# A change to a kernel

A Trainium2 kernel in raw Bass. Each change is traced through the code before it is run; then its result is given, and at the end why.

## The inputs

From the reference program:

~~~python
D_MODEL = 1024
BATCH = 1
SEQ = 512
DEPTH = 1
CHUNK = 64
QBLK = 128
N_HEADS_A = 4
HEAD_DIM_A = 64
V_DIM_A = 2 * HEAD_DIM_A
ATTN_WIDTH = N_HEADS_A * V_DIM_A
CONV_WIDTH = D_MODEL // 2
CONV_K = 31
N_REL_BUCKETS = 32
REL_MAX_DIST = 128
N_GROUPS = 8
EXPERTS_PER_GROUP = 8
N_EXPERTS = N_GROUPS * EXPERTS_PER_GROUP
TOP_K = 2
D_EXPERT = D_MODEL // 2
MOE_BLK = 128
EPS = 1e-6
Q_COLS = N_HEADS_A * 2 * HEAD_DIM_A
K_COLS = N_HEADS_A * 2 * HEAD_DIM_A
V_COLS = ATTN_WIDTH
GLU_COLS = 2 * CONV_WIDTH
GATE_COLS = 2 * D_MODEL
IN_COLS = Q_COLS + K_COLS + V_COLS + GLU_COLS + GATE_COLS
kernel_name = "hybrid_diffattn_conformer_hmoe_block"
_drawn_inputs = setup_inputs
def setup_inputs(seed: int = 0) -> dict:
    key = jax.random.key(seed)
    ks = jax.random.split(key, 26)
    def nrm(k, shape, scale):
        return jax.random.normal(k, shape, jnp.float32) * scale
    L, D = DEPTH, D_MODEL
    return {
        "x": nrm(ks[0], (BATCH, SEQ, D), 1.0),
        "w_in": nrm(ks[1], (L, D, IN_COLS), D ** -0.5),
        "lambda_q1": nrm(ks[2], (L, HEAD_DIM_A), 0.1),
        "lambda_k1": nrm(ks[3], (L, HEAD_DIM_A), 0.1),
        "lambda_q2": nrm(ks[4], (L, HEAD_DIM_A), 0.1),
        "lambda_k2": nrm(ks[5], (L, HEAD_DIM_A), 0.1),
        "g_subln": 1.0 + nrm(ks[6], (L, V_DIM_A), 0.02),
        "rel_bias": nrm(ks[7], (N_REL_BUCKETS, N_HEADS_A), 0.2),
        "w_attn_up": nrm(ks[8], (L, ATTN_WIDTH, D), ATTN_WIDTH ** -0.5),
        "w_dw": nrm(ks[9], (L, CONV_K, CONV_WIDTH), CONV_K ** -0.5),
        "b_dw": nrm(ks[10], (L, CONV_WIDTH), 0.02),
        "g_conv_ln": 1.0 + nrm(ks[11], (L, CONV_WIDTH), 0.02),
        "b_conv_ln": nrm(ks[12], (L, CONV_WIDTH), 0.02),
        "w_conv_pw2": nrm(ks[13], (L, CONV_WIDTH, D), CONV_WIDTH ** -0.5),
        "b_conv_pw2": nrm(ks[14], (L, D), 0.02),
        "w_out": nrm(ks[15], (L, D, D), D ** -0.5),
        "g_mix": 1.0 + nrm(ks[16], (L, D), 0.02),
        "g_ffn": 1.0 + nrm(ks[17], (L, D), 0.02),
        "w_router_group": nrm(ks[18], (L, D, N_GROUPS), D ** -0.5),
        "b_router_group": nrm(ks[19], (L, N_GROUPS), 0.01),
        "w_router_expert": nrm(ks[20], (L, D, N_EXPERTS), D ** -0.5),
        "b_router_expert": nrm(ks[21], (L, N_EXPERTS), 0.01),
        "w_exp_gate": nrm(ks[22], (L, N_EXPERTS, D, D_EXPERT), D ** -0.5),
        "w_exp_up": nrm(ks[23], (L, N_EXPERTS, D, D_EXPERT), D ** -0.5),
        "w_exp_down": nrm(ks[24], (L, N_EXPERTS, D_EXPERT, D), D_EXPERT ** -0.5),
        "g_final": 1.0 + nrm(ks[25], (D,), 0.02),
    }
def setup_inputs(seed=0):
    import zlib
    import numpy as np
    out = dict(_drawn_inputs(seed))
    spreads = {}
    factors = {'g_subln': 10.534,
     'g_conv_ln': 13.082,
     'b_conv_ln': 13.62,
     'b_conv_pw2': 10.194,
     'b_router_group': 25.118,
     'b_router_expert': 30.363,
     'g_final': 7.924,
     'lambda_k2': 2.728,
     'g_ffn': 5.582}
    for name, (base, spread) in spreads.items():
        noise = np.random.default_rng([zlib.crc32(name.encode()), seed]).standard_normal(out[name].shape)
        drawn = base * np.exp(spread * noise) if base else spread * noise
        out[name] = __import__('jax').numpy.asarray(drawn.astype(out[name].dtype))
    for name, factor in factors.items():
        out[name] = (out[name] * factor).astype(out[name].dtype)
    return out
~~~

## The kernel

This version passes the check below. Parts that the changes do not touch are left out, as marked.

~~~python
import math
from contextlib import ExitStack
import numpy as np
import concourse.bass as bass
from concourse import mybir
F32 = mybir.dt.float32
I32 = mybir.dt.int32
U32 = mybir.dt.uint32
F32R = mybir.dt.float32r
ALU = mybir.AluOpType
ACT = mybir.ActivationFunctionType
X = mybir.AxisListType.X
P = 128
SEQ, D = 512, 1024
T = SEQ // P
KD = D // P
# ... lines 17 to 22 left out
BUCKETS, MAX_DIST = 32, 128
GROUPS, EPG = 8, 8
NE = GROUPS * EPG
DE = 512
BLK = 64
# ... lines 28 to 33 stand in the diff
EPS = 1e-6
LAM_INIT = 0.8 - 0.6 * math.exp(0.0)
NEG = -3.0e38
# ... lines 37 to 41 left out
VEC, NVEC = {}, 0
for _n, _r in VEC_ROWS:
    VEC[_n] = NVEC
# ... lines 45 to 52 stand in the diff
def constants():
    c = np.zeros((P, NCONST), np.float32)
    def put(name, value):
        a, w = CONST[name]
        value = np.asarray(value, np.float32)
        c[:value.shape[0], a:a + w] = value
    p = np.arange(P)[:, None]
    put("ident", np.eye(P))
    put("flip", np.eye(P)[::-1])
# ... lines 62 to 68 stand in the diff
    put("half", p // BLK - 1)
    put("ahead", p < AHEAD)
    put("ahead_slot", np.tile(BLK * np.arange(AHEAD), (P, 1)))
    put("mask", np.where(np.arange(P)[None] // CHUNK > p // CHUNK, NEG, 0.0))
    rel = np.arange(5 * P) - (SEQ - 1)
    n = np.abs(rel)
    exact = BUCKETS // 4
    nf = np.maximum(n, 1).astype(np.float32)
    large = exact + (np.log(nf / np.float32(exact)) / np.float32(math.log(MAX_DIST / exact))
                     * np.float32(exact)).astype(np.int32)
    bucket = np.where(rel > 0, BUCKETS // 2, 0) + np.where(n < exact, n, np.minimum(large, 2 * exact - 1))
    put("bucket", np.arange(BUCKETS)[:, None] == bucket[None])
# ... lines 81 to 105 left out
CHUNKS = ["glu_b", "glu_a", "q", "k", "v", "g0", "g1", "g2", "g3", "pw2", "up", "o0"]
# ... lines 107 to 109 left out
PLACE = {"glu_b": 0, "glu_a": 1, "q": 0, "k": 1, "v": 0, "g0": 1, "g1": 0, "g2": 1, "g3": 0,
# ... lines 111 to 125 left out
        for _ in range(n):
# ... lines 127 to 136 left out
def block_kernel(nc, a, out):
# ... lines 138 to 140 left out
    bias_dram = nc.dram_tensor("bias_rows", [HEADS, 5 * P], F32, kind="Internal").ap()
    with ExitStack() as ctx:
        def sb(name, shape, dt=F32):
            return ctx.enter_context(nc.sbuf_tensor("sb_" + name, shape, dt))
# ... lines 145 to 148 left out
        def ps(name, shape):
            return ctx.enter_context(nc.psum_tensor("ps_" + name, shape, F32))
        def sem(name):
            return ctx.enter_context(nc.semaphore(name))
        consts = sb("consts", [P, NCONST])
# ... lines 154 to 178 left out
        def const(name, rows=P):
            at, w = CONST[name]
            return consts[0:rows, at:at + w]
        ident = const("ident")
# ... lines 183 to 210 left out
        def out_high(half, c, n=1):
# ... lines 212 to 231 left out
        def temp(*shape, rows=P):
            n = math.prod(shape)
            place = spare
            assert place[1] + n <= 7168
            view = place[0][0:rows, place[1]:place[1] + n]
            place[1] += n
            if len(shape) == 2:
                view = view.rearrange("p (a b) -> p a b", b=shape[1])
            if len(shape) == 3:
                view = view.rearrange("p (a b c) -> p a b c", b=shape[1], c=shape[2])
            if len(shape) == 4:
                view = view.rearrange("p (a b c d) -> p a b c d", b=shape[1], c=shape[2], d=shape[3])
            return view
        at_row, ge = temp(2 * T, P), temp(2 * T, MAXB + 1)
        in_block, at_pos = temp(2 * T, MAXB), temp(2 * T, BLK)
        hot_e, hot_sum = temp(2, T, NE), temp(T, NE)
        logits, sel, rank = temp(T, GROUPS + NE), temp(T, GROUPS, EPG), temp(T, NE)
        g_e, hot_g, hot_1, hot_2, le = (temp(T, EPG) for _ in range(5))
        gbest, code, m1, m2, d_e, gden, eden = (temp(T) for _ in range(7))
        eblk_b, table_m = temp(P, rows=NE), temp(MAXB, rows=NE)
        ecount, eblk, eend, ecmp = temp(1, rows=NE), temp(1, rows=NE), temp(1, rows=NE), temp(SEQ // BLK, rows=NE)
        over_64, extra = temp(T, AHEAD), temp(AHEAD)
# ... lines 254 to 259 stand in the diff
        ps_t = ps("aT", [P, 512])
        ps_o = ps("o", [P, 512])
        ps_oT = ps("oT", [P, 512])
        e1_inverse = ps_s[:, 0, 0:1]
        ln_rstd = ps_oT
        conv_sum = [ps_s[:, 0, :], ps_s[:, 1, :], ps_t[:, :], ps_o[:, :]]
        ps_gu, ps_rows, ps_hTb = bank
        ps_actT = ps_t
# ... lines 268 to 275 left out
        link_v = sem("link_v")
# ... lines 277 to 305 left out
        in_w = [sem(f"in_w{i}") for i in range(3)]
        in_w1 = [sem(f"in_w1_{i}") for i in range(3)]
        place_free = sem("place_free")
        gu_used, down_used = sem("gu_used"), sem("down_used")
        hot_b, rows_done, rows_ready = sem("hot_b"), sem("rows_done"), sem("rows_ready")
        hTb_done, hTb_ready = sem("hTb_done"), sem("hTb_ready")
        gsig_ready, act_ready = sem("gsig_ready"), sem("act_ready")
        actT_done, actT_ready = sem("actT_done"), sem("actT_ready")
        y_free, y_ready, idx_ready = sem("y_free"), sem("y_ready"), sem("idx_ready")
# ... lines 315 to 320 stand in the diff
        z_ready, z_sq, z_rms, fin_ready, out_done = sem("z_ready"), sem("z_sq"), sem("z_rms"), sem("fin_ready"), sem("out_done")
        col = [0]
        def cols(n):
            col[0] += n
            assert col[0] <= 512
            return small[:, col[0] - n:col[0]]
        ssq, rms, rstd = cols(T), cols(T), cols(T)
        lam_dot, lam_e, neg_lam, gsub = cols(2), cols(2), cols(1), cols(1)
        nmax, esum, eratio = cols(4), cols(2 * HEADS * T), cols(2)
        osq, orms, orstd, esum_rec = cols(HEADS * T), cols(HEADS * T), cols(HEADS * T), cols(HEADS * T)
        ssq2, rms2, rstd2 = cols(T), cols(T), cols(T)
        ssq3, rms3, rstd3 = cols(T), cols(T), cols(T)
        wts = cols(2 * T)
        dest, cdest = cols(2 * T), cols(2 * T)
# ... lines 335 to 340 stand in the diff
        osq_junk = sb("osq_junk", [P, 2, P])
        sq2 = sb("sq2", [P, 2, SEQ])
        ln = sb("ln", [P, SEQ])
# ... lines 344 to 366 left out
        def chunk_ready(eng, name):
            before = [c for c in CHUNKS[:CHUNKS.index(name)] if PLACE[c] == PLACE[name]]
            eng.wait_ge(in_ring[PLACE[name]], 16 * (len(before) + 1))
# ... lines 370 to 378 left out
        block = ctx.enter_context(nc.Block())
        @block.sync
        def _(sp):
            for t in range(T):
                sp.dma_start(x[:, t, :], ap("x")[0, t * P:(t + 1) * P, :]).then_inc(in_x[t], 16)
            at = 0
            for name, rows in VEC_ROWS:
                src = {"g_mix": "g_mix", "b_pw2": "b_conv_pw2", "b_dw": "b_dw", "g_ln": "g_conv_ln",
                       "b_ln": "b_conv_ln", "g_sub": "g_subln"}[name]
                sp.dma_start(rows29[at:at + rows, :], ap(src)[0].rearrange("(r p) -> r p", p=P)).then_inc(in_small, 16)
                at += rows
            sp.dma_start(taps_row[:, :], ap("w_dw")[0]).then_inc(in_small, 16)
            sp.dma_start(rb_sb[:, :], ap("rel_bias")).then_inc(in_small, 16)
            for n, name in enumerate(CHUNKS):
                before = [c for c in CHUNKS[:n] if PLACE[c] == PLACE[name]]
# ... lines 394 to 397 left out
                if name in ("up", "pw2"):
                    src = ap("w_attn_up" if name == "up" else "w_conv_pw2")[0].rearrange("(c p) n -> p c n", p=P)
                    sp.dma_start(chunk(name), src).then_inc(in_ring[PLACE[name]], 16)
                else:
                    sp.dma_start(chunk(name), chunk_src[name]).then_inc(in_ring[PLACE[name]], 16)
                if name == "glu_b":
                    sp.dma_start(consts[:, P:], ap("consts")[:, P:]).then_inc(in_const2, 16)
                    for j, lam in enumerate(("lambda_q1", "lambda_k1", "lambda_q2", "lambda_k2")):
                        sp.dma_start(lam_in[:, j, :], ap(lam)[0].partition_broadcast(P)).then_inc(in_bcast, 16)
                if name == "q":
                    sp.dma_start(g_ffn[:, :], ap("g_ffn")[0].partition_broadcast(P)).then_inc(in_router, 16)
                    sp.dma_start(b_r[:, 0:GROUPS], ap("b_router_group")[0].partition_broadcast(P)).then_inc(in_router, 16)
                    sp.dma_start(b_r[:, GROUPS:], ap("b_router_expert")[0].partition_broadcast(P)).then_inc(in_router, 16)
# ... lines 411 to 417 left out
            def load_third(b, i, e, landed):
                dst = weights[:, place(b, 2 * i, 2), :, :]
                if i < 2:
                    sp.dma_start(dst.rearrange("p a c n -> p (a c n)"),
                                 (wg, wu)[i][e].rearrange("e p n -> (e p) n")).then_inc(landed[i], 16)
                else:
                    sp.dma_start(dst.rearrange("p a c n -> p a (c n)"),
                                 wd[e].rearrange("e p h n -> (e p) h n")).then_inc(landed[i], 16)
            sp.wait_ge(scores_done, STEPS)
            sp.dma_start(w_o1, w_out[:, :, NW:D]).then_inc(in_o1, 16)
            zero, one = slice(0, 1), slice(1, 2)
            tile_ready(sp, *LAST_TILE["pw2"])
            for t in range(T):
                sp.dma_start(x[:, t, :], ap("x")[0, t * P:(t + 1) * P, :]).then_inc(in_x[t], 16)
            load_third(1, 1, one, in_w1)
            tile_ready(sp, *LAST_TILE["up"])
            load_third(1, 2, one, in_w1)
            tile_ready(sp, "out", 2 * T - 1)
            for i in range(3):
                load_third(0, i, zero, in_w)
# ... lines 438 to 457 stand in the diff
                    .then_inc(in_y[t], 16)
            for t in range(T):
                sp.wait_ge(fin_ready, t + 1)
                sp.dma_start(out[0, t * P:(t + 1) * P, :], x[:, t, :]).then_inc(out_done, 16)
            sp.wait_ge(out_done, 16 * T)
        @block.gpsimd
        def _(pool):
            pool.memset(pad[:, :, 0:TAPS - 1], 0.0).then_inc(pad_zero, 1)
            pool.memset(hTs[:, 2 * SEQ * KD:], 0.0).then_inc(pad_zero, 1)
            pool.memset(tick[:, 0:2], 0.0).then_inc(tick_set, 1)
            pool.wait_ge(tick_set, 1)
            def split(n):
# ... lines 470 to 479 left out
                pool.tensor_tensor(w_low[name][:, :, j * P:(j + 1) * P], raw, high.bitcast(F32), ALU.subtract).then_inc(w_split, 1)
            for n in range(len(PIECES)):
# ... lines 482 to 485 left out
                if n == 3:
                    pool.wait_ge(bias_out, 16)
                    for h in range(HEADS):
                        row = bias_dram[h, 0:SEQ]
# ... lines 490 to 492 left out
            def u_part(c):
                pool.wait_ge(u_high, c + 1)
                pool.tensor_tensor(u_lo[:, c, :], conv[:, c, :], u_hi[:, c, :].bitcast(F32), ALU.subtract).then_inc(u_low, 1)
            def wide_part(name, j, high, n, low):
                pool.wait_ge(high, n)
                at = slice(j * P, (j + 1) * P)
                pool.tensor_tensor(wide_low[name][:, :, at], chunk(name)[:, :, at], wide_high[name][:, :, at].bitcast(F32),
                                   ALU.subtract).then_inc(low, 1)
            def out_part(q):
                half, c = q // 4, q % 4 * 2
                pool.wait_ge(out_w_high, q + 1)
                pool.tensor_tensor(out_low(half)[:, c:c + 2, :], out_weights(half)[:, c:c + 2, :],
                                   out_high(half, c, 2).bitcast(F32), ALU.subtract).then_inc(out_w_low, 1)
# ... lines 506 to 520 left out
            def scatter(b, parity):
                pool.wait_ge(y_ready, b + 1)
                pool.wait_ge(idx_ready, b + 1)
                pool.wait_ge(tick_set, b + 1)
                pool.tensor_tensor(tick[:, 1:2], tick[:, 0:1], tick[:, 0:1], ALU.mult).then_inc(tick_set, 1)
                pool.indirect_dma_start(
                    out=y_dram, out_offset=bass.IndirectOffsetOnAxis(ap=idx[:, parity:parity + 1], axis=0),
                    in_=y_sb[:, parity, :], in_offset=None, bounds_check=4 * SEQ - 1,
                    oob_is_err=False).then_inc(y_out[parity], 16)
            def release(b, parity, count):
                pool.wait_ge(y_out[parity], 16 * count)
                if not (isinstance(b, int) and b == 0):
                    pool.wait_ge(y_free, b)
                pool.tensor_tensor(tick[:, 2:3], tick[:, 0:1], tick[:, 0:1], ALU.mult).then_inc(y_free, 1)
# ... lines 535 to 549 stand in the diff
            def link(ins):
                n_link[0] += 1
                ins.then_inc(link_s, 1)
                act_e.wait_ge(link_s, n_link[0])
            act_e.dma_start(consts[:, 0:P], ap("consts")[:, 0:P]).then_inc(in_const, 16)
# ... lines 555 to 620 left out
            def copy_aT(s):
# ... lines 622 to 625 left out
                act_e.activation(aT[:, s % 2, 0:n], ps_t[:, 0:n], ACT.Copy).then_inc(aT_ready, 1)
# ... lines 627 to 732 left out
            def block_scalar(b):
                act_e.wait_ge(gu_used, 2 * b + 2)
# ... lines 735 to 738 left out
                act_e.wait_ge(down_used, b + 1)
                if not isinstance(b, int):
                    act_e.wait_ge(y_free, b - 1)
                act_e.activation(y_sb[:, of_parity(b), :].rearrange("p a s -> p (a s)"), ps_y, ACT.Copy)\
# ... lines 743 to 751 stand in the diff
                act_e.activation(h2[:, t, :], x[:, t, :], ACT.Square, scale=D ** -0.5,
                                 accum_out=ssq3[:, t:t + 1]).then_inc(z_sq, 1)
                act_e.wait_ge(z_sq, t + 1)
                act_e.activation(rms3[:, t:t + 1], ssq3[:, t:t + 1], ACT.Sqrt, bias=eps_col).then_inc(z_rms, 1)
        @block.vector
        def _(dve):
            n_link = [0]
            def link(ins):
                n_link[0] += 1
                ins.then_inc(link_v, 1)
                dve.wait_ge(link_v, n_link[0])
            dve.memset(small[:, 511:512], EPS).then_inc(eps_set, 1)
            def square_x(t):
                dve.wait_ge(in_x[t], 16)
                dve.tensor_tensor_reduce(out=xn[:, t, :], in0=x[:, t, :], in1=x[:, t, :], scale=1.0 / D, scalar=0.0,
                                         op0=ALU.mult, op1=ALU.add, accum_out=ssq[:, t:t + 1]).then_inc(x_sq, 1)
# ... lines 768 to 782 left out
            for c in range(KD):
                dve.wait_ge(hT_high, c + 1)
                dve.scalar_tensor_tensor(out=hT_low[:, c, :], in0=bank_of("xT", c)[:, :],
                                         scalar=vec[:, VEC["g_mix"] + c:VEC["g_mix"] + c + 1], in1=hT[:, c, :].bitcast(F32),
                                         op0=ALU.mult, op1=ALU.subtract).then_inc(copied("xT", c), 1)
# ... lines 788 to 792 left out
            def conv_products(group):
                for k, c in group:
                    if k:
                        dst = conv[:, c, :] if k == TAPS - 1 else conv_sum[c]
                        dve.wait_ge(conv_step, CONV_AT[k - 1, c] + 1)
                        dve.scalar_tensor_tensor(out=dst, in0=pad[:, c, k:k + SEQ], scalar=taps[:, c, k:k + 1],
                                                 in1=conv_sum[c], op0=ALU.mult, op1=ALU.add).then_inc(conv_step, 1)
# ... lines 800 to 817 left out
                dve.tensor_tensor(strip[:, h, 3 * P:4 * P], dst[:, 3 * P:4 * P], const("mask"), ALU.add)\
# ... lines 819 to 834 left out
            def combine(s):
# ... lines 836 to 843 left out
                dve.scalar_tensor_tensor(out=a_sb[:, b, 0:n], in0=ps_s[:, 1, 0:n], scalar=eratio[:, b:b + 1],
                                         in1=e_sb[:, b, 0:n], op0=ALU.mult, op1=ALU.add).then_inc(a_ready, 1)
# ... lines 846 to 863 left out
            for s in range(STEPS):
                add_bias(s)
                combine(s)
                if s == 6:
                    tile_ready(dve, "mean", 0)
                    for c in range(KC):
                        dve.scalar_tensor_tensor(out=conv[:, c, :], in0=bank_of("mean", 0)[:, :], scalar=-1.0 / CW,
                                                 in1=conv[:, c, :], op0=ALU.mult, op1=ALU.add).then_inc(xc_ready, 1)
                    dve.wait_ge(xc_ready, KC)
                    dve.engine_nop().then_inc(copied("mean", 0), 1)
# ... lines 874 to 881 left out
            def gate_conv(m):
                dve.wait_ge(gate_ready, 2 * m + 1)
                tile_ready(dve, "yc", m)
                dve.scalar_tensor_tensor(out=gates[:, m + KD, :], in0=bank_of("yc", m)[:, :],
                                         scalar=vec[:, VEC["b_pw2"] + m:VEC["b_pw2"] + m + 1],
                                         in1=gates[:, m + KD, :], op0=ALU.add, op1=ALU.mult).then_inc(copied("yc", m), 1)
            def gate_attn(m):
# ... lines 889 to 893 left out
                dve.tensor_tensor(ya, ya, gates[:, m + KD, :], ALU.add).then_inc(merged, 1)
# ... lines 895 to 942 left out
            lane8 = const("lane8").unsqueeze(1).to_broadcast([P, T, EPG])
            first_max(logits[:, :, 0:GROUPS], gbest, code, hot_g)
            dve.tensor_tensor(g_e, logits[:, :, 0:GROUPS], over(gbest, EPG), ALU.subtract).then_inc(g_exp_in, 1)
# ... lines 946 to 952 left out
            dve.tensor_tensor(d_e, m2, m1, ALU.subtract).then_inc(e_exp_in, 1)
            for k, hot in enumerate((hot_1, hot_2)):
                link(dve.tensor_tensor(hot_e[:, k].rearrange("p t (g j) -> p t g j", g=GROUPS), group_hot,
                                       hot.unsqueeze(2).to_broadcast([P, T, GROUPS, EPG]), ALU.mult))
            dve.tensor_tensor(hot_sum, hot_e[:, 0], hot_e[:, 1], ALU.add).then_inc(hot_ready, 1)
            pos8 = const("pos").unsqueeze(1).to_broadcast([P, 2 * T, BLK])
            pos4 = const("pos").unsqueeze(1).to_broadcast([P, T, BLK])
            ranks = ps_o[:, 0:T * NE].rearrange("p (t e) -> p t e", t=T)
            dve.wait_ge(count_done, 1)
            link(dve.tensor_copy(ecount, ps_t[0:NE, 0:1]))
            link(dve.tensor_scalar(ecmp, const("block", NE)[:, 0:SEQ // BLK], float(BLK), ecount, ALU.mult, ALU.is_lt))
            link(dve.tensor_reduce(eblk, ecmp, X, ALU.add))
            link(dve.tensor_scalar(eblk, eblk, const("ahead", NE), 0.0, ALU.subtract, ALU.max))
            dve.tensor_scalar(eblk_b, const("ones", NE), eblk, None, ALU.mult).then_inc(nblk_ready, 1)
            dve.wait_ge(rank_done, 1)
            link(dve.tensor_tensor(onehot, over(ranks[:, :, 0], BLK), pos4, ALU.is_equal))
            dve.tensor_tensor(onehot, onehot, over(hot_sum[:, :, 0], BLK), ALU.mult).then_inc(hot_b, 1)
# ... lines 970 to 976 stand in the diff
            dve.engine_nop().then_inc(listed, 1)
            link(dve.scalar_tensor_tensor(out=extra, in0=first_slot[:, 0:AHEAD], scalar=-float(BLK),
                                          in1=const("ahead_slot"), op0=ALU.add, op1=ALU.subtract))
            link(dve.tensor_copy(first_slot[:, 0:AHEAD], const("ahead_slot")))
            link(dve.scalar_tensor_tensor(out=over_64, in0=ranks[:, :, 0:AHEAD], scalar=float(BLK),
                                          in1=extra.unsqueeze(1).to_broadcast([P, T, AHEAD]),
                                          op0=ALU.is_ge, op1=ALU.mult))
            link(dve.tensor_tensor(rank, ranks, first_slot.unsqueeze(1).to_broadcast([P, T, NE]), ALU.add))
            link(dve.tensor_tensor(rank[:, :, 0:AHEAD], rank[:, :, 0:AHEAD], over_64, ALU.add))
            for k in range(2):
                link(dve.tensor_tensor(hot_c, hot_e[:, k], rank, ALU.mult))
                link(dve.tensor_reduce(slot_of.rearrange("p (t k) -> p t k", k=2)[:, :, k], hot_c, X, ALU.add))
            dve.tensor_scalar(dest, slot_of, -float(BLK), None, ALU.add).then_inc(loop_v, 2)
            def sorted_places():
                link(dve.tensor_scalar(ecap, const("ahead", NE), float(BLK), ecount, ALU.mult, ALU.min))
                link(dve.tensor_tensor(erest, ecount, ecap, ALU.subtract))
                dve.tensor_scalar(erest_b, const("ones", NE), erest, None, ALU.mult).then_inc(rest_ready, 1)
                dve.wait_ge(rest_done, 1)
                link(dve.tensor_copy(cstart, ps_oT[:, 0:NE]))
                link(dve.tensor_scalar(cstart[:, 0:AHEAD], cstart[:, 0:AHEAD], -float(BLK) - STATIC, None, ALU.add))
                link(dve.tensor_scalar(over_c, ranks[:, :, 0:AHEAD], float(BLK), STATIC, ALU.is_ge, ALU.mult))
                link(dve.tensor_tensor(crank, ranks, cstart.unsqueeze(1).to_broadcast([P, T, NE]), ALU.add))
                link(dve.tensor_tensor(crank[:, :, 0:AHEAD], crank[:, :, 0:AHEAD], over_c, ALU.add))
                for k in range(2):
                    link(dve.tensor_tensor(hot_c, hot_e[:, k], crank, ALU.mult))
                    ins = dve.tensor_reduce(cdest.rearrange("p (t k) -> p t k", k=2)[:, :, k], hot_c, X, ALU.add)
                    if k == 0:
                        link(ins)
                    else:
# ... lines 1006 to 1019 stand in the diff
                link(dve.scalar_tensor_tensor(out=dpos, in0=dblk, scalar=-float(BLK), in1=slot_of,
                                              op0=ALU.mult, op1=ALU.add))
                link(dve.tensor_scalar(dpos, dpos, float(BLK), None, ALU.add))
                link(dve.tensor_tensor(in_block, ge[:, :, 0:MAXB], ge[:, :, 1:MAXB + 1], ALU.subtract))
                link(dve.tensor_tensor(at_pos, over(dpos, BLK), pos8, ALU.is_equal))
                link(dve.tensor_tensor(at_row[:, :, 0:BLK], at_pos, over(const("row"), BLK), ALU.mult))
                dve.tensor_copy(at_row[:, :, BLK:P], at_row[:, :, 0:BLK]).then_inc(slots_in, 1)
            def take_slots():
                dve.wait_ge(slots_done, 1)
                link(dve.tensor_scalar(slots[:, :], ps_slots[:, 0:MAXB], 0.0, FAR, ALU.is_equal, ALU.mult))
                link(dve.scalar_tensor_tensor(out=slots[:, :], in0=ps_slots[:, 0:MAXB], scalar=const("half"),
                                              in1=slots[:, :], op0=ALU.add, op1=ALU.add))
# ... lines 1032 to 1041 left out
            def block_onehot():
# ... lines 1043 to 1045 left out
                dve.tensor_tensor(onehot, onehot2[:, :, 0, :], onehot2[:, :, 1, :], ALU.add).then_inc(hot_b, 1)
            def next_onehot(before, after):
                dve.wait_ge(loop_v, before)
                dve.tensor_tensor(hot_k, over(cdest, BLK), pos8, ALU.is_equal).then_inc(loop_v, 1)
                dve.wait_ge(loop_v, after)
                dve.tensor_scalar(cdest, cdest, -float(BLK), None, ALU.add).then_inc(loop_v, 1)
                dve.tensor_tensor(onehot, onehot2[:, :, 0, :], onehot2[:, :, 1, :], ALU.add).then_inc(hot_b, 1)
# ... lines 1053 to 1062 left out
            def sorted_to_block(start):
                dve.tensor_copy(hTb.rearrange("p c (g s) -> p c g s", g=2),
                                hTs[:, bass.ds(start, BLK * KD)].rearrange("p (s g c) -> p c g s", g=2, c=4))\
                    .then_inc(hTb_ready, 1)
# ... lines 1067 to 1069 left out
            def list_rows(b, block_slots):
                if not isinstance(b, int):
                    dve.wait_ge(y_free, b - 1)
                dve.tensor_copy(idx[:, of_parity(b)], block_slots).then_inc(idx_ready, 1)
# ... lines 1074 to 1077 left out
            sorted_places()
            gate_and_up(0)
            copy_rows(2)
# ... lines 1081 to 1086 stand in the diff
                next_onehot(2 * b + 4, 2 * b + 5)
                gate_and_up(b)
                rows_to_sorted(b + 2, at)
                dve.wait_ge(hTs_ready, b)
                sorted_to_block(dve.value_load(start, min_val=0, max_val=2 * SEQ * KD))
                list_rows(b, block_slots)
            gate_and_up(1)
            copy_rows(3)
            next_onehot(6, 7)
            rows_to_sorted(3, slice(0, BLK * KD))
# ... lines 1097 to 1106 stand in the diff
            n = GATHERED + AHEAD
# ... lines 1108 to 1117 stand in the diff
                for k in range(2):
                    ins = dve.scalar_tensor_tensor(out=x[:, t, :], in0=yb[:, t, k, :], scalar=wts[:, 2 * t + k:2 * t + k + 1],
                                                   in1=x[:, t, :], op0=ALU.mult, op1=ALU.add)
# ... lines 1121 to 1137 left out
        def _(pe):
            mm = pe.matmul
# ... lines 1140 to 1195 left out
            for h in range(HEADS):
                dst = open_tile("strip", h)
                mm(dst[:, :], const("flip"), strip[:, h, :], start=True, stop=True).then_inc(tile_done, 1)
# ... lines 1199 to 1310 left out
            def out_tile(t, half):
                dst = open_tile("out", 2 * t + half)
                rows = slice(t * P, (t + 1) * P)
# ... lines 1314 to 1337 left out
            ones, before = const("ones"), const("before")
# ... lines 1339 to 1353 left out
            mm(ps_t[0:1, 192:193], eblk, ones[0:NE, 0:1], start=True, stop=True).then_inc(start_done, 1)
            pe.wait_ge(table_in, 1)
            mm(ps_oT[0:1, 0:MAXB], ones[0:NE, 0:1], table_m, start=True, stop=True).then_inc(table_done, 1)
# ... lines 1357 to 1368 left out
            def transpose_rows():
                for c in range(4):
                    last = pe.transpose(ps_hTb[:, c * P:(c + 1) * P], rows_sb[:, c * P:(c + 1) * P], ident)
# ... lines 1372 to 1376 left out
            def rest_of_experts():
                pe.wait_ge(rest_ready, 1)
                mm(ps_oT[:, 0:NE], erest_b, before[0:NE, 0:NE], start=True, stop=True).then_inc(rest_done, 1)
# ... lines 1380 to 1393 stand in the diff
                                  hTb[:, c, half * BLK:(half + 1) * BLK],
                                  weights[:, slice(6 * (parity % 2) + half, 6 * (parity % 2) + half + 3, 2), c, g * 256:(g + 1) * 256],
                                  start=half + c == 0, stop=half * c == 3)
                last.then_inc(gu_used, 1)
            def transpose_act(b):
                pe.wait_ge(act_ready, b + 1)
# ... lines 1400 to 1411 stand in the diff
                                  weights[:, place(parity, 4 + half), 2 * j + g, :],
                                  start=half + j == 0, stop=half * j == 1)
                if half:
                    last.then_inc(down_used, 1)
            def first_block():
                pe.wait_ge(hTb_ready, 1)
                gate_up_half(0, 0, 0)
# ... lines 1419 to 1421 left out
                gate_up_half(0, 0, 1)
# ... lines 1423 to 1426 left out
                down_half(0, 0, 0)
                pe.wait_ge(rows_ready, 2)
                transpose_rows()
                down_half(0, 0, 1)
            def second_block():
# ... lines 1432 to 1437 stand in the diff
                gather([2])
                transpose_act(1)
                gather([3])
                pe.wait_ge(actT_ready, 2)
                down_half(1, 1, 0)
# ... lines 1443 to 1452 stand in the diff
                gather([2, 3])
                gate_up_half(b, parity, 1)
# ... lines 1455 to 1458 left out
                gather([0])
                pe.wait_ge(actT_ready, b + 1)
                down_half(b, parity, 0)
# ... lines 1462 to 1474 stand in the diff
                for parity in range(2):
                    block_with_gather(2 * i + parity + AHEAD, parity)
# ... lines 1477 to 1489 stand in the diff
def kernel(**inputs):
    import concourse.bacc as bacc
# ... lines 1492 to 1494 left out
    for name in _INS:
        v = np.ascontiguousarray(inputs[name])
# ... lines 1497 to 1499 left out
    a["consts"] = nc.dram_tensor("in_consts", (P, NCONST), F32, kind="ExternalInput").ap()
    out = nc.dram_tensor("out_0", (1, SEQ, D), F32, kind="ExternalOutput").ap()
# ... lines 1502 to 1504 left out
~~~

## The check

Each version is built for the chip and then run in the instruction-level simulator with its race detector on. The run must end, and the outputs must be finite and agree with the reference within bounds. A version can fail by a data race, a semaphore race, a deadlock, NaN or inf, wrong values, a read of memory that it has not written, or a refusal by the build. The simulator fills memory that was never written with NaN and refuses most reads of bytes that still belong to an earlier tile.

## Change 1, to the kernel above

~~~diff
--- before.py
+++ after.py
@@ -28,6 +28,8 @@
 AHEAD = 2
 MAXB = 80
 MINLOOP = 2 * SEQ // BLK
+MAXPOS = 112
+NOROWS = 1000.0
 GATHERED = 2 * SEQ // BLK - AHEAD
 WORK = 64 + 2 * SEQ * KD + BLK * KD
 NW = 512
@@ -45,8 +47,10 @@
     NVEC += _r
 CONST = {}
 _at = 0
-for _n, _w in [("ident", P), ("before", P), ("ones", P), ("pos", BLK), ("block", MAXB + 1),
-               ("flip", P), ("lane8", EPG), ("row", 2 * T), ("half", 1), ("ahead", 1), ("ahead_slot", AHEAD), ("mask", P), ("bucket", 5 * P)]:
+for _n, _w in [("ident", P), ("before", P), ("ones", P), ("pos", BLK), ("block", MAXPOS),
+               ("flip", P), ("lane8", EPG), ("row", 2 * T), ("half", 1), ("ahead", 1), ("ahead_slot", AHEAD), ("mask", P),
+               ("turn", MAXPOS), ("class_before", NE), ("nat_add", MAXPOS), ("load_add", MAXPOS), ("expert", 1),
+               ("first_pos", 1), ("number", 1), ("class", 2), ("bucket", 5 * P)]:
     CONST[_n] = (_at, _w)
     _at += _w
 NCONST = _at
@@ -62,7 +66,16 @@
     put("before", p < np.arange(P)[None])
     put("ones", np.ones((P, P)))
     put("pos", np.tile(np.arange(BLK), (P, 1)))
-    put("block", np.tile(np.arange(MAXB + 1), (P, 1)))
+    put("block", np.tile(np.arange(MAXPOS), (P, 1)))
+    pos, late, e = np.arange(MAXPOS), np.arange(MAXPOS) - MINLOOP, np.arange(NE)[:, None]
+    put("turn", np.where((late >= 0) & (late % 2 == e % 2), late // 2, -1))
+    put("class_before", (e < e.T) & (e % 2 == e.T % 2))
+    put("nat_add", np.where(late < 0, pos, late // 2 + NOROWS)[None])
+    put("load_add", np.minimum(pos + 1, MINLOOP)[None])
+    put("expert", e)
+    put("first_pos", e % 2 + MINLOOP)
+    put("number", p + 1)
+    put("class", e % 2 == np.arange(2)[None])
     put("lane8", np.tile(np.arange(EPG), (P, 1)))
     tk = np.arange(2 * T)[None]
     put("row", 2 * (2 * (P * (tk // 2) + p) + tk % 2) + 1)
@@ -254,6 +267,9 @@
         slot_of, crank, hot_c = temp(2 * T), temp(T, NE), temp(T, NE)
         ecap, erest, efirst, erest_b = temp(1, rows=NE), temp(1, rows=NE), temp(1, rows=NE), temp(P, rows=NE)
         cstart, over_c, starts_m = temp(NE), temp(T, AHEAD), temp(MAXB, rows=NE)
+        late_lo, late_n, turn_lo, turn_hi, nat_of, pos_of = (temp(1, rows=NE) for _ in range(6))
+        late_b, hot_pos, from_pos = temp(P, rows=NE), temp(MAXPOS, rows=NE), temp(MAXPOS, rows=NE)
+        fewer, load_q, nat_row, turns = temp(MAXPOS), temp(1), temp(MAXPOS, rows=1), temp(1, rows=1)
         first_slot, dest64, dblk, dpos = temp(NE), temp(2 * T), temp(2 * T), temp(2 * T)
         bank = [ps(f"proj{i}", [P, 512]) for i in range(NBANK)]
         ps_s = ps("scores", [P, 2, 512])
@@ -315,6 +331,8 @@
         y_out = [sem(f"y_out{i}") for i in range(2)]
         listed = sem("listed")
         rest_ready, rest_done, starts_in, starts_done = sem("rest_ready"), sem("rest_done"), sem("starts_in"), sem("starts_done")
+        late_in, late_done, loads_in, loads_done = sem("late_in"), sem("late_done"), sem("loads_in"), sem("loads_done")
+        turns_listed = sem("turns_listed")
         hTs_ready = sem("hTs_ready")
         loop_v = sem("loop_v")
         in_gfin, in_y = sem("in_gfin"), [sem(f"in_y{t}") for t in range(T)]
@@ -335,6 +353,9 @@
         small_i = sb("small_i", [P, MAXB], I32)
         count_i = sb("count_i", [1, 1], I32)
         start_i = sb("start_i", [1, MAXB], I32)
+        tables = consts[0:1, CONST["bucket"][0]:CONST["bucket"][0] + 3 * MAXPOS + P].bitcast(I32)
+        expert_at, nat_at, load_at = (tables[:, n * MAXPOS:(n + 1) * MAXPOS] for n in range(3))
+        load_pos, load_count = tables[:, 3 * MAXPOS:], sb("load_count", [1, 1], I32)
         slots = sb("slots", [P, MAXB])
         idx = sb("idx", [P, 2], U32)
         tick = sb("tick", [1, 3])
@@ -438,20 +459,27 @@
             load_third(1, 0, one, in_w1)
             sp.wait_ge(listed, 1)
             sp.dma_start(g_fin[:, :], ap("g_final").partition_broadcast(P)).then_inc(in_gfin, 16)
-            nblk = sp.value_load(count_i[0:1, 0:1], min_val=MINLOOP, max_val=MAXB - AHEAD)
-            with sp.Fori(0, nblk) as i:
-                e = sp.value_load(small_i[0:1, bass.ds(i, 1)], min_val=0, max_val=NE - 1)
+            def load_expert_weights(n, e, pos):
                 for third in range(3):
                     if third == 0:
-                        sp.wait_ge(gu_used, 2 * i + 2)
+                        sp.wait_ge(gu_used, 2 * pos + 2)
                     if third == 2:
-                        sp.wait_ge(down_used, i + 1)
-                    sp.wait_ge(in_w[third], 16 * i + 16)
+                        sp.wait_ge(down_used, pos + 1)
+                    sp.wait_ge(in_w[third], 16 * n + 16)
                     if third == 0:
                         sp.sem_inc(place_free, 1)
-                    load_third(i + AHEAD, third, bass.ds(e, 1), in_w)
-            sp.wait_ge(y_out[0], 16 * ((nblk + AHEAD + 1) // 2))
-            sp.wait_ge(y_out[1], 16 * ((nblk + AHEAD) // 2))
+                    load_third(pos + AHEAD, third, bass.ds(e, 1), in_w)
+            with sp.Fori(0, MINLOOP) as i:
+                load_expert_weights(i, sp.value_load(small_i[0:1, bass.ds(i, 1)], min_val=0, max_val=NE - 1), i)
+            sp.wait_ge(turns_listed, 1)
+            npos = sp.value_load(count_i[0:1, 0:1], min_val=MINLOOP, max_val=MAXPOS - AHEAD)
+            loads = sp.value_load(load_count[0:1, 0:1], min_val=0, max_val=NE)
+            with sp.Fori(0, loads) as n:
+                pos = sp.value_load(load_pos[0:1, bass.ds(n, 1)], min_val=MINLOOP, max_val=MAXPOS - AHEAD)
+                e = sp.value_load(expert_at[0:1, bass.ds(pos, 1)], min_val=0, max_val=NE - 1)
+                load_expert_weights(n + MINLOOP, e, pos)
+            for parity in range(2):
+                sp.wait_ge(y_out[parity], 16 * (npos // 2 + AHEAD // 2))
             for t in range(T):
                 dst = dense[:, t * 2048:(t + 1) * 2048]
                 sp.dma_start(dst, y_dram[4 * t * P:4 * (t + 1) * P, :].rearrange("(p r) n -> p (r n)", r=4))\
@@ -535,15 +563,13 @@
             scatter(0, 0)
             scatter(1, 1)
             release(0, 0, 1)
-            pool.wait_ge(listed, 1)
-            nblk = pool.value_load(count_i[0:1, 0:1], min_val=MINLOOP, max_val=MAXB - AHEAD)
-            with pool.Fori(0, nblk // 2) as i:
+            pool.wait_ge(turns_listed, 1)
+            npos = pool.value_load(count_i[0:1, 0:1], min_val=MINLOOP, max_val=MAXPOS - AHEAD)
+            with pool.Fori(0, npos // 2) as i:
                 scatter(2 * i + 2, 0)
                 release(2 * i + 1, 1, i + 1)
                 scatter(2 * i + 3, 1)
                 release(2 * i + 2, 0, i + 2)
-            with pool.If((nblk & 1) > 0):
-                scatter(nblk + (AHEAD - 1), 0)
         @block.scalar
         def _(act_e):
             n_link = [0]
@@ -743,9 +769,9 @@
                     .then_inc(y_ready, 1)
             for b in range(AHEAD):
                 block_scalar(b)
-            act_e.wait_ge(listed, 1)
-            nblk = act_e.value_load(count_i[0:1, 0:1], min_val=MINLOOP, max_val=MAXB - AHEAD)
-            with act_e.Fori(0, nblk) as i:
+            act_e.wait_ge(turns_listed, 1)
+            npos = act_e.value_load(count_i[0:1, 0:1], min_val=MINLOOP, max_val=MAXPOS - AHEAD)
+            with act_e.Fori(0, npos) as i:
                 block_scalar(i + AHEAD)
             for t in range(T):
                 act_e.wait_ge(z_ready, t + 1)
@@ -970,7 +996,6 @@
             dve.wait_ge(start_done, 1)
             link(dve.tensor_scalar(eend, ps_t[0:NE, 128:129], 0.0, None, ALU.add))
             dve.tensor_scalar(table_m, const("block", NE)[:, 0:MAXB], eend, None, ALU.is_ge).then_inc(table_in, 1)
-            link(dve.tensor_scalar(count_i[0:1, 0:1], ps_t[0:1, 192:193], float(MINLOOP), None, ALU.max))
             link(dve.tensor_scalar(first_slot, ps_t[:, 64:64 + NE], float(BLK), float(AHEAD * BLK), ALU.mult, ALU.add))
             dve.wait_ge(table_done, 1)
             link(dve.tensor_scalar(small_i[0:1, :], ps_oT[0:1, 0:MAXB], float(NE - 1), None, ALU.min))
@@ -1006,14 +1031,43 @@
                         ins.then_inc(loop_v, 1)
             def sorted_starts():
                 link(dve.tensor_tensor(efirst, eend, eblk, ALU.subtract))
+                link(dve.tensor_scalar(late_lo, efirst, float(MINLOOP), None, ALU.max))
+                dve.tensor_scalar(late_n, eend, float(MINLOOP), late_lo, ALU.max, ALU.subtract).then_inc(late_in, 1)
                 link(dve.tensor_scalar(efirst, efirst, float(BLK), None, ALU.mult))
                 link(dve.tensor_scalar(starts_m, const("block", NE)[:, 0:MAXB], float(BLK), efirst, ALU.mult, ALU.subtract))
                 link(dve.tensor_scalar(starts_m, starts_m, 0.0, erest, ALU.max, ALU.min))
                 dve.tensor_scalar(starts_m, starts_m, float(KD), None, ALU.mult).then_inc(starts_in, 1)
                 dve.wait_ge(starts_done, 1)
                 link(dve.tensor_copy(start_i[0:1, :], ps_t[0:1, 256:256 + MAXB]))
+            def late_turns():
+                turn, ones_e, pos = const("turn", NE), const("ones", NE), const("block", NE)
+                dve.wait_ge(late_done, 1)
+                link(dve.tensor_copy(turn_lo, ps_oT[0:NE, 336:337]))
+                link(dve.tensor_tensor(turn_hi, turn_lo, late_n, ALU.add))
+                link(dve.tensor_scalar(hot_pos, turn, turn_hi, None, ALU.is_ge))
+                link(dve.scalar_tensor_tensor(out=hot_pos, in0=turn, scalar=turn_lo, in1=hot_pos,
+                                              op0=ALU.is_ge, op1=ALU.subtract))
+                link(dve.tensor_scalar(nat_of, late_lo, -NOROWS, turn_lo, ALU.add, ALU.subtract))
+                link(dve.tensor_scalar(pos_of, turn_lo, 2.0, const("first_pos", NE), ALU.mult, ALU.add))
+                link(dve.tensor_scalar(from_pos, pos, pos_of, None, ALU.is_ge))
+                dve.tensor_scalar(late_b, ones_e, late_n, 1.0, ALU.mult, ALU.min).then_inc(loads_in, 1)
+            def list_turns():
+                upto = ps_oT[:, 224:224 + MAXPOS]
+                dve.wait_ge(loads_done, 1)
+                link(dve.tensor_scalar(fewer, upto, const("number"), None, ALU.is_lt))
+                dve.tensor_reduce(load_q, fewer, X, ALU.add).then_inc(loads_in, 1)
+                link(dve.tensor_copy(expert_at[0:1, :], ps_oT[0:1, 0:MAXPOS]))
+                link(dve.tensor_tensor(nat_row, ps_oT[0:1, MAXPOS:2 * MAXPOS], const("nat_add", 1), ALU.add))
+                link(dve.tensor_scalar(nat_at[0:1, :], nat_row, float(MAXB - AHEAD - 1), None, ALU.min))
+                link(dve.tensor_tensor(load_at[0:1, :], upto[0:1, :], const("load_add", 1), ALU.add))
+                link(dve.tensor_copy(load_count[0:1, 0:1], upto[0:1, MAXPOS - 1:MAXPOS]))
+                link(dve.tensor_reduce(turns, ps_oT[0:1, 338:340], X, ALU.max))
+                link(dve.tensor_scalar(count_i[0:1, 0:1], turns, 2.0, float(MINLOOP), ALU.mult, ALU.add))
+                dve.wait_ge(loads_done, 2)
+                link(dve.tensor_copy(load_pos[0:1, :], ps_oT[0:1, 344:344 + P]))
+                dve.engine_nop().then_inc(turns_listed, 1)
             def prepare_slots():
-                blocks64 = const("block").unsqueeze(1).to_broadcast([P, 2 * T, MAXB + 1])
+                blocks64 = const("block")[:, 0:MAXB + 1].unsqueeze(1).to_broadcast([P, 2 * T, MAXB + 1])
                 link(dve.tensor_scalar(dest64, slot_of, 1.0 / BLK, None, ALU.mult))
                 link(dve.tensor_tensor(ge, over(dest64, MAXB + 1), blocks64, ALU.is_ge))
                 link(dve.tensor_reduce(dblk, ge, X, ALU.add))
@@ -1081,6 +1135,7 @@
             next_onehot(4, 5)
             rows_to_block(2)
             sorted_starts()
+            late_turns()
             prepare_slots()
             def block_with_gather(b, at, start, block_slots):
                 copy_rows(b + 2)
@@ -1097,10 +1152,11 @@
             dve.wait_ge(hTs_ready, 1)
             sorted_to_block(dve.value_load(start_i[0:1, 0:1], min_val=0, max_val=2 * SEQ * KD))
             take_slots()
+            list_turns()
             list_rows(0, slots[:, 0:1])
             list_rows(1, slots[:, 1:2])
             weigh_choices()
-            nblk = dve.value_load(count_i[0:1, 0:1], min_val=MINLOOP, max_val=MAXB - AHEAD)
+            npos = dve.value_load(count_i[0:1, 0:1], min_val=MINLOOP, max_val=MAXPOS - AHEAD)
             with dve.Fori(0, GATHERED) as i:
                 block_with_gather(i + AHEAD, bass.ds(BLK * KD * (i + 1), BLK * KD), start_i[0:1, 1:][:, bass.ds(i, 1)],
                                   slots[:, AHEAD:][:, bass.ds(i, 1)])
@@ -1108,10 +1164,12 @@
             copy_rows(n + 2)
             rows_to_sorted(n + 2, slice(BLK * KD * (n - 1), BLK * KD * n))
             dve.wait_ge(hTs_ready, n)
-            with dve.Fori(GATHERED, nblk) as i:
+            with dve.Fori(GATHERED, npos) as i:
                 gate_and_up(i + AHEAD)
-                sorted_to_block(dve.value_load(start_i[0:1, 1:][:, bass.ds(i, 1)], min_val=0, max_val=2 * SEQ * KD))
-                list_rows(i + AHEAD, slots[:, AHEAD:][:, bass.ds(i, 1)])
+                nat = dve.value_load(nat_at[0:1, bass.ds(i + 1, 1)], min_val=0, max_val=MAXB - AHEAD - 1)
+                sorted_to_block(dve.value_load(start_i[0:1, bass.ds(nat, 1)], min_val=0, max_val=2 * SEQ * KD))
+                nat = dve.value_load(nat_at[0:1, bass.ds(i, 1)], min_val=0, max_val=MAXB - AHEAD - 1)
+                list_rows(i + AHEAD, slots[:, AHEAD:][:, bass.ds(nat, 1)])
             yb = dense[:, 0:T * 2048].rearrange("p (t k d) -> p t k d", t=T, k=2)
             def add_experts(t):
                 dve.wait_ge(in_y[t], 16)
@@ -1380,14 +1438,26 @@
             def start_rows():
                 pe.wait_ge(starts_in, 1)
                 mm(ps_t[0:1, 256:256 + MAXB], ones[0:NE, 0:1], starts_m, start=True, stop=True).then_inc(starts_done, 1)
-            def gate_up_half(b, parity, half):
+            def turn_starts():
+                pe.wait_ge(late_in, 1)
+                mm(ps_oT[0:NE, 336:337], const("class_before", NE), late_n, start=True, stop=True)
+                mm(ps_oT[0:1, 338:340], late_n, const("class", NE), start=True, stop=True).then_inc(late_done, 1)
+            def turn_rows():
+                pe.wait_ge(loads_in, 1)
+                mm(ps_oT[0:1, 0:MAXPOS], const("expert", NE), hot_pos, start=True, stop=True)
+                mm(ps_oT[0:1, MAXPOS:2 * MAXPOS], nat_of, hot_pos, start=True, stop=True)
+                mm(ps_oT[:, 224:224 + MAXPOS], late_b, from_pos, start=True, stop=True).then_inc(loads_done, 1)
+            def load_row():
+                pe.wait_ge(loads_in, 2)
+                mm(ps_oT[0:1, 344:344 + P], load_q, ident, start=True, stop=True).then_inc(loads_done, 1)
+            def gate_up_half(b, parity, half, loads=None):
                 if half == 0:
                     if isinstance(b, int):
                         pe.wait_ge((in_w, in_w1)[b][0], 16)
                         pe.wait_ge((in_w, in_w1)[b][1], 16)
                     else:
-                        pe.wait_ge(in_w[0], 16 * b)
-                        pe.wait_ge(in_w[1], 16 * b)
+                        pe.wait_ge(in_w[0], 16 * (b if loads is None else loads + 1))
+                        pe.wait_ge(in_w[1], 16 * (b if loads is None else loads + 1))
                 for c in range(4):
                     for g in range(2):
                         last = mm(ps_gu[g * BLK:(g + 1) * BLK, :].rearrange("p (a n) -> p a n", a=2),
@@ -1400,12 +1470,12 @@
                 for c in range(2):
                     last = pe.transpose(ps_actT[:, c * P:(c + 1) * P], act_jf[:, c, :], ident)
                 last.then_inc(actT_done, 1)
-            def down_half(b, parity, half):
+            def down_half(b, parity, half, loads=None):
                 if half == 0:
                     if isinstance(b, int):
                         pe.wait_ge((in_w, in_w1)[b][2], 16)
                     else:
-                        pe.wait_ge(in_w[2], 16 * b)
+                        pe.wait_ge(in_w[2], 16 * (b if loads is None else loads + 1))
                 for j in range(2):
                     for g in range(2):
                         last = mm(ps_y[g * BLK:(g + 1) * BLK, :], actT[:, j, half * BLK:(half + 1) * BLK],
@@ -1432,6 +1502,7 @@
                 pe.wait_ge(hTb_ready, 2)
                 gate_up_half(1, 1, 0)
                 start_rows()
+                turn_starts()
                 pe.wait_ge(hot_b, 3)
                 gather([0, 1])
                 gate_up_half(1, 1, 1)
@@ -1443,10 +1514,12 @@
                 pe.wait_ge(rows_ready, 3)
                 transpose_rows()
                 slot_rows()
+                turn_rows()
                 pe.wait_ge(hot_b, 4)
                 gather([0])
                 down_half(1, 1, 1)
                 gather([1])
+                load_row()
             def block_with_gather(b, parity):
                 pe.wait_ge(hTb_ready, b + 1)
                 gate_up_half(b, parity, 0)
@@ -1462,13 +1535,14 @@
                 gather([1])
                 down_half(b, parity, 1)
             def block_products(b, parity):
+                loads = pe.value_load(load_at[0:1, bass.ds(b - AHEAD, 1)], min_val=1, max_val=MAXPOS)
                 pe.wait_ge(hTb_ready, b + 1)
-                gate_up_half(b, parity, 0)
-                gate_up_half(b, parity, 1)
+                gate_up_half(b, parity, 0, loads)
+                gate_up_half(b, parity, 1, loads)
                 transpose_act(b)
                 pe.wait_ge(actT_ready, b + 1)
-                down_half(b, parity, 0)
-                down_half(b, parity, 1)
+                down_half(b, parity, 0, loads)
+                down_half(b, parity, 1, loads)
             first_block()
             second_block()
             with pe.Fori(0, GATHERED // 2) as i:
@@ -1477,13 +1551,11 @@
             gather([2, 3])
             pe.wait_ge(rows_ready, GATHERED + AHEAD + 2)
             transpose_rows()
-            pe.wait_ge(listed, 1)
-            nblk = pe.value_load(count_i[0:1, 0:1], min_val=MINLOOP, max_val=MAXB - AHEAD)
-            with pe.Fori(GATHERED // 2, nblk // 2) as i:
+            pe.wait_ge(turns_listed, 1)
+            npos = pe.value_load(count_i[0:1, 0:1], min_val=MINLOOP, max_val=MAXPOS - AHEAD)
+            with pe.Fori(GATHERED // 2, npos // 2) as i:
                 for parity in range(2):
                     block_products(2 * i + parity + AHEAD, parity)
-            with pe.If((nblk & 1) > 0):
-                block_products(nblk + (AHEAD - 1), 0)
 _INS = ["x", "w_in", "lambda_q1", "lambda_k1", "lambda_q2", "lambda_k2", "g_subln", "rel_bias", "w_attn_up", "w_dw",
         "b_dw", "g_conv_ln", "b_conv_ln", "w_conv_pw2", "b_conv_pw2", "w_out", "g_mix", "g_ffn", "w_router_group",
         "b_router_group", "w_router_expert", "b_router_expert", "w_exp_gate", "w_exp_up", "w_exp_down", "g_final"]
~~~

### Trace

1. Hunks in order.
- Constants: `MAXPOS = 112`, `NOROWS = 1000.0`; `block` widens to 112; eight new columns groups in `consts`.
- New `temp` views in `spare`: `late_lo` to `turns`.
- Semaphores `late_in`, `late_done`, `loads_in`, `loads_done`, `turns_listed`.
- `tables`: an I32 view over `consts` row 0, `bucket` columns, 464 of 640 wide; `load_count` new.
- SP: 16 fixed loads, then `loads` late loads; final `y_out` waits use `npos`.
- Pool, ACT: loops over `npos` after `turns_listed`; odd tail removed.
- DVE: the early `count_i` write goes; `late_lo`, `late_n`, `late_turns`, `list_turns`; last loop indexes through `nat_at`.
- PE: `turn_starts`, `turn_rows`, `load_row` write `ps_oT`; `in_w` waits use `load_at`; odd tail removed.

2. Space. New temp columns: 6 + 128 + 112 + 112 + 112 + 1 + 112 + 1 = 584. The printed temps sum, line by line, to 1672 + 1152 + 768 + 800 + 160 + 28 + 208 + 11 + 10 + 520 + 131 + 152 + 88 = 5700; with 584 that is 6284, under the assert's 7168. The start of `spare` is left out. `consts` grows by 31 + 405 = 436 columns, 1744 bytes per partition; the SBUF total cannot be formed.

3. PSUM ranges in `ps_oT`, one bank of 512 columns: 0:112, 112:224, 224:336, 336, 338:340, 344:472. They are disjoint and inside the bank. Each matmul has `start=True, stop=True`. The Trainium skill, "PSUM — Partial Sum Buffer", states that such a matmul clears written-bits, not data, so 338:340 survives `turn_rows` and is read correctly by `tensor_reduce(turns, ...)`.

4. Are earlier readers of `ps_oT` ordered before `turn_starts`? `tensor_copy(cstart, ps_oT[:, 0:NE])` and the `small_i` read are linked, and come before `sorted_starts`, whose `late_n` instruction increments `late_in`. PE waits `late_in >= 1`. Closed by that wait. `turn_rows` waits `loads_in >= 1`, raised by the `late_b` instruction after the linked read of column 336. Also closed.

5. Is `load_row` ordered against the reads in `list_turns`? The lines:
- `dve.tensor_reduce(load_q, fewer, X, ALU.add).then_inc(loads_in, 1)` brings `loads_in` to 2.
- PE: `pe.wait_ge(loads_in, 2)`, then `mm(ps_oT[0:1, 344:344 + P], load_q, ident, ...)`.
- DVE continues at once with `tensor_copy(expert_at, ps_oT[0:1, 0:MAXPOS])`, the `nat_row` add, the `load_at` add and `load_count` copy from `upto[0:1]`, and the reduce of `ps_oT[0:1, 338:340]`.
- `dve.wait_ge(loads_done, 2)` comes only after those five reads.

The matmul writes partition 0 of the bank; the five reads are partition 0 of the same bank: same bank, quadrant 0, different columns. The increment that releases PE fires before the reads are issued, and the wait that follows the matmul stands after them, so neither order is established. The same skill page states that two engines on one bank and quadrant collide even at disjoint columns, and that guarding must be by bank and quadrant, not address.

6. Does PE's earlier work delay `load_row` behind something later on DVE? Before it PE runs `wait_ge(hot_b, 4)`, `gather([0])`, `down_half(1, 1, 1)`, `gather([1])`. `hot_b` reaches 4 in `next_onehot(6, 7)`, which precedes `list_turns`. The `down_half(1, 1, 1)` call has `half = 1` and holds no wait. The body of `gather` is left out. No printed wait names an increment that DVE makes after the five reads: `turns_listed` itself depends on `loads_done >= 2`. The PE write and the DVE reads are unordered in the printed lines: a bank conflict.

7. Deadlock check. DVE `late_turns` needs `late_done`; PE reaches `turn_starts` after `start_rows`, which needs `starts_in`, raised just before in `sorted_starts`. `list_turns` needs `turn_rows`, which follows `rows_ready >= 3` and `slot_rows`, the same point `take_slots` already waits for. `load_row` needs `load_q`, produced without PE's later work. ACT waits `turns_listed` after `block_scalar(1)`, Pool after `release(0, 0, 1)`; DVE raises it without waiting on either's loop, and `list_rows(0)`, `list_rows(1)` follow it directly. No cycle is visible.

8. Unlinked DVE writes. `late_n` is read by `turn_hi` after `late_done`, which follows `late_in`. In `sorted_starts`, `efirst` is rewritten after the linked `late_lo` read; the unlinked `late_n` instruction reads `eend` and `late_lo`, neither rewritten there. `loads_in` has one incrementing engine; the second increment follows `loads_done >= 1`, which follows PE's first wait. No ambiguity.

9. Table readers. `load_at` is loaded in `block_products` after `pe.wait_ge(turns_listed, 1)`; SP reads `count_i`, `load_count`, `load_pos`, `expert_at` after the same wait; DVE reads `nat_at` after its own linked write. The reader of `bucket` is in omitted lines.

10. Counts. Fixed loads n = 0..15 raise `in_w` to 16(n + 2), the preload being 16. For position p < 16, `load_at` = p + 1, wait 16(p + 2): p = 14 gives 256, met by load 14; p = 15 gives 272. For p ≥ 16, `load_add` = 16 and the wait is 16(17 + upto[p]). Late load n raises `in_w` to 16(18 + n). `load_pos[n]` counts positions with upto < n + 1, the first position where upto reaches n + 1, whose wait is 16(18 + n). These agree provided upto rises by one at a time; experts with `late_n > 0` in one class have distinct `turn_lo`, and classes differ in parity, so it does. SP waits `gu_used >= 2·pos + 2`, block pos done, and loads the place of block pos + 2, the same parity: sound.

11. Indices. `nat_at[p]` = `late_lo − turn_lo + late//2` for an occupied position, 1000 plus clamped to 77 for an empty one; `slots[:, AHEAD:]` has 78 columns. For p < 16 `turn` is −1, `hot_pos` is 0, `nat_at` = p. The last trip reads `nat_at[npos]`, at most 110, inside 112. `npos` = 2·turns + 16 is even, so the removed tails are not needed; each parity scatters `npos // 2 + 1` times, matching SP's wait. `place_free` now counts loads rather than blocks.

12. Operands. Each new DVE instruction has at most one PSUM tensor input, and SBUF operands start at partition 0. Matmul outputs are fp32 and at most 128 columns.

13. Weighing. Counts, indices and waits close. The one fault in the printed lines is step 5: the `load_row` matmul into `ps_oT` against DVE's reads of partition 0 in that bank, unordered on every schedule, with actual overlap dependent on timing. It arises during the second block, before any late loop. Forecast: the race detector stops the run there with a PSUM bank conflict.

Verdict before the run: it fails with a data race (chance of passing: 30 in 100).

### Result

The version failed with a data race.

~~~text
PsumBankConflict: PSUM bank conflict (core 0): PE WRITE(ps_oT) and the earlier DVE READ(ps_oT) both use PSUM bank 7, partitions 0-31, and nothing orders them: the earlier instruction is DVE instruction #438 and engine PE is only synchronized with DVE instructions through #437.
Prior Instruction I-2045 : DVE TensorCopy out=[dt.int32@sb_consts_set+1241:[[1881, 1], [1, 112]]] in=[dt.float32@ps_oT_set:[[512, 1], [1, 112]]]  update:S[link_v]++1
Current Instruction I-4317 :  PE Matmult wait:S[loads_in]>=2 out=[dt.float32@ps_oT_set+344:[[512, 1], [1, 128]]] in=[dt.float32@sb_consts_set:[[1881, 128], [1, 128]], dt.float32@sb_work_set+7234:[[8832, 128], [1, 1]]] start_tensor_calc=True stop_tensor_calc=True tile_size=(128, 32) tile_position=(0, 0)  update:S[loads_done]++1
~~~

## Trying a fix

Step 5 of the trace found this fault: DVE #437 is the `load_q` reduce that raises `loads_in` to 2, #438 the `expert_at` copy reading `ps_oT` columns 0:112, and the PE write at column 344 is `load_row`, in bank 7, partitions 0-31. The release must follow all five linked reads.

~~~diff
--- before.py
+++ after.py
@@ -1056,5 +1056,4 @@
                 dve.wait_ge(loads_done, 1)
                 link(dve.tensor_scalar(fewer, upto, const("number"), None, ALU.is_lt))
-                dve.tensor_reduce(load_q, fewer, X, ALU.add).then_inc(loads_in, 1)
                 link(dve.tensor_copy(expert_at[0:1, :], ps_oT[0:1, 0:MAXPOS]))
                 link(dve.tensor_tensor(nat_row, ps_oT[0:1, MAXPOS:2 * MAXPOS], const("nat_add", 1), ALU.add))
@@ -1064,4 +1063,5 @@
                 link(dve.tensor_reduce(turns, ps_oT[0:1, 338:340], X, ALU.max))
                 link(dve.tensor_scalar(count_i[0:1, 0:1], turns, 2.0, float(MINLOOP), ALU.mult, ALU.add))
+                dve.tensor_reduce(load_q, fewer, X, ALU.add).then_inc(loads_in, 1)
                 dve.wait_ge(loads_done, 2)
                 link(dve.tensor_copy(load_pos[0:1, :], ps_oT[0:1, 344:344 + P]))
~~~

Each of the five reads is linked, so it completes before the moved reduce can raise `loads_in` to 2. `load_row` then writes after them, and `load_pos` is read after `loads_done` reaches 2. Nothing between needs that matmul, so no new cycle arises; counts and space are unchanged. The risk is a second fault hidden until now in the late loops or later users of the bank. Passing is somewhat more likely than not. Chance of passing: 69 in 100.

The patched version passed the check.

The pass confirms that releasing `load_row` after the linked reads closes the conflict in bank 7, and that no second fault showed in the simulated run; the patched version was not run on a chip. The patch cures the fault and keeps the whole change. The matmul, and with it what PE issues after `load_row()`, now waits for the five reads and for the linked writes of `nat_at` and `count_i`. The sentence of the try that the release must follow all five reads is too strict: placing the reads after `dve.wait_ge(loads_done, 2)` would order them as well. The late loops brought no failure.

## Why change 1 failed

The deciding rule comes from the Trainium skill, "PSUM — Partial Sum Buffer": two engines must be kept apart by bank and quadrant, not by address. Before the change this matmul did not exist, and the matmul in `rest_of_experts`, into the same bank, waited for an increment that DVE raised after its linked read of `small_i`'s values there.

A chip would be harmed whenever the two accesses overlap in time (not run): that page states that a collision raises `PSUM_COLLISION` and that colliding reads mostly return wrong data, here expert and position tables.

The trace in hindsight. The forecast was right, and step 5 decided it. Step 6 rested on the left-out body of `gather`; the message settles that nothing there orders PE past DVE #437. Steps 2 and 9 rested on left-out lines (start of `spare`, reader of `bucket`). The build accepted the space. The printed lines still do not show the reader of `bucket`, but the patched version passed with it as it was, so the check met no fault there. The trace named no second fault, and none showed.

To carry over. When a new matmul writes spare columns of a PSUM bank that another engine still reads, check that each read of the same bank and quadrant is ordered on one side of the matmul: either it completes before the increment that releases the matmul, or it waits for the matmul's completion. An increment that follows only the write of the matmul's input does not order the reads placed after it.
